# A change to a kernel

A Trainium2 kernel in Tile. Each change is traced through the code before it is run; then its result is given, and at the end why.

## The inputs

From the reference program:

~~~python
D_MODEL = 1024
BATCH = 1
SEQ = 256
DEPTH = 1
CHUNK = 64
EPS = 1e-6
N_BRANCH = 2
CONV_DIM = D_MODEL
CONV_WIDTH = 3
SSM_EXPAND = 2
D_SSM = SSM_EXPAND * D_MODEL
SSM_HEAD_DIM = 64
SSM_HEADS = D_SSM // SSM_HEAD_DIM
SSM_GROUPS = 8
SSM_STATE = 128
SSM_CONV_WIDTH = 4
SSM_CONV_DIM = D_SSM + 2 * SSM_GROUPS * SSM_STATE
DT_MIN = 1e-3
DT_MAX = 1e-1
D_FF = 4 * D_MODEL
N_MOD = 6
HEAD_DIM = 64
FOX_HEADS = 8
DIFF_HEADS = 4
FOX_WIDTH = FOX_HEADS * HEAD_DIM
DIFF_WIDTH = DIFF_HEADS * 2 * HEAD_DIM
MIX_WIDTH = FOX_WIDTH + DIFF_WIDTH
IN_WIDTH = 3 * FOX_WIDTH + FOX_HEADS + 3 * DIFF_WIDTH
D_FF_2 = ((8 * D_MODEL // 3 + 255) // 256) * 256
BLOCK_Q = 128
_drawn_inputs = setup_inputs
def setup_inputs(seed=0):
    out = dict(first_inputs(seed))
    for name, value in second_inputs(seed + 1).items():
        if name != "x":
            out[name + "_2"] = value
    return out
def setup_inputs(seed=0):
    import zlib
    import numpy as np
    out = dict(_drawn_inputs(seed))
    spreads = {}
    factors = {'ssm_conv_b': 8.0,
     'd_skip': 7.037,
     'ssm_norm_w': 3.275,
     'ln1_g_2': 8.0,
     'ln2_g_2': 8.0,
     'b_f_2': 8.0,
     'fox_qk_g_2': 8.0,
     'diff_qk_g_2': 8.0,
     'diff_lam_2': 3.197,
     'diff_norm_g_2': 26.428}
    for name, (base, spread) in spreads.items():
        noise = np.random.default_rng([zlib.crc32(name.encode()), seed]).standard_normal(out[name].shape)
        drawn = base * np.exp(spread * noise) if base else spread * noise
        out[name] = __import__('jax').numpy.asarray(drawn.astype(out[name].dtype))
    for name, factor in factors.items():
        out[name] = (out[name] * factor).astype(out[name].dtype)
    return out
~~~

## The kernel

This version passes the check below. Parts that the changes do not touch are left out, as marked.

~~~python
from contextlib import ExitStack
import concourse.bass as bass
import concourse.tile as tile
from concourse import mybir
from concourse.masks import make_identity
from concourse._compat import with_exitstack
F32 = mybir.dt.float32
F32R = mybir.dt.float32r
AF = mybir.ActivationFunctionType
ALU = mybir.AluOpType
AX = mybir.AxisListType
D = 1024
S = 256
EPS = 1e-6
# ... lines 15 to 20 left out
WH_BUFS = 4
WL_BUFS = 4
# ... lines 23 to 31 left out
def tile_hybrid_blocks(ctx: ExitStack, tc: tile.TileContext, a: dict, out: bass.AP, dbg=None):
    nc = tc.nc
    PSUM = bass.MemoryType.PSUM
    const = ctx.enter_context(tc.tile_pool(name="const", bufs=1))
    raw_p = ctx.enter_context(tc.tile_pool(name="raw", bufs=RAW_BUFS))
    w_p = ctx.enter_context(tc.tile_pool(name="w", bufs=W_BUFS))
# ... lines 38 to 41 left out
    ps_acc = ctx.enter_context(tc.tile_pool(name="psacc", bufs=4, space=PSUM))
    ps_mm = ctx.enter_context(tc.tile_pool(name="psmm", bufs=2, space=PSUM))
# ... lines 44 to 55 left out
    cur = {}
    def phase(name):
        st_ = ExitStack()
        cur["p"] = st_.enter_context(tc.tile_pool(name=name, bufs=1, reuse_waits="tile"))
        return st_
    def lpair(name, dt=F32):
        return cur["p"].tile([128, 2, 256], dt, tag="lp", name=name, bufs=cur["n"])
    def flat(t):
        return t.rearrange("p a b -> p (a b)")
    def split(f, name, mk=None):
        if mk is None:
            h, l, _ = halves(name)
# ... lines 68 to 80 left out
    def do_load():
        i = st["load"]
        ap = units[i][1]
        kk, n = ap.shape[1], ap.shape[2]
# ... lines 85 to 90 left out
    def do_split(part=None):
# ... lines 92 to 96 left out
        if part != 1:
            v = raws.pop(i)
            kk = v.shape[1]
            nn = v.shape[1] * v.shape[2]
            wh = w_p.tile([128, 2048], F32R, tag="wh", name="wh", bufs=WH_BUFS)[:, :nn].rearrange("p (k n) -> p k n", k=kk)
            wl = w_p.tile([128, 2048], F32R, tag="wl", name="wl", bufs=WL_BUFS)[:, :nn].rearrange("p (k n) -> p k n", k=kk)
            for q in range(2):
                sl = slice(q * kk // 2, (q + 1) * kk // 2)
                act(wh[:, sl, :], v[:, sl, :], AF.Copy)
            half_done[i] = (v, wh, wl)
        if part != 0:
            v, wh, wl = half_done.pop(i)
            kk = v.shape[1]
            for q in range(2):
                sl = slice(q * kk // 2, (q + 1) * kk // 2)
                e_ = pool if i < 8 and q == 0 else dve
# ... lines 113 to 128 left out
    def split_by_hand():
        i = st["split"]
        v = raws.pop(i)
        kk, nn = v.shape[1], v.shape[1] * v.shape[2]
        wh = w_p.tile([128, 2048], F32R, tag="wh", name="wh", bufs=WH_BUFS)
        wl = w_p.tile([128, 2048], F32R, tag="wl", name="wl", bufs=WL_BUFS)
# ... lines 135 to 137 left out
        def part(q, eng):
            sl = slice(q * nn // 4, (q + 1) * nn // 4)
# ... lines 140 to 161 left out
        for _, fn in due:
# ... lines 163 to 174 left out
    nhalf = const.tile([128, 8], F32, name="nhalf")
# ... lines 176 to 181 left out
    before = const.tile([128, 128], F32, name="before")
    pool.tensor_scalar(before, tri3[:, 0, :], 1.0, None, op0=ALU.subtract)
    def rstd(ss, n, mul, name):
        ms = const.tile([128, n], F32, tag="ms", name=name + "m", bufs=4)
        rs = const.tile([128, n], F32, tag="rs", name=name + "r", bufs=6)
        dve.tensor_scalar(ms, ss, mul, EPS, op0=ALU.mult, op1=ALU.add)
# ... lines 188 to 200 left out
        ps = aux("adaps")
# ... lines 202 to 205 left out
    def ada_cols_of(blk, sec, rows):
        gate = {1: 0, 2: 2}.get(sec)
# ... lines 208 to 213 left out
        if gate is not None:
            scr = dram_p.tile([2, 512], F32, name=f"gscr{blk}{sec}")
            src = rows.rearrange("(j r) c -> j r c", r=32)[gate : gate + 2, 0, :]
            nc.gpsimd.dma_start(scr, src)
            ada_gate[blk, sec] = scr
    def ada_units(blk, sec):
        w = a["w_ada" if blk == 0 else "w_ada_2"][0]
        def one(k):
            def fn(v):
                if k == 0:
                    ada_acc_start(blk, sec)
                t = acc_tiles[blk, sec]
                for q in range(2):
                    sl = slice(1024 * q, 1024 * q + 1024)
                    dve.scalar_tensor_tensor(t[:, sl], v[:, 0, sl], ada_c[-1][:, 8 * blk + k : 8 * blk + k + 1], t[:, sl],
                                             op0=ALU.mult, op1=ALU.add)
                if k == 7:
                    at(2, lambda: ada_finish(blk, sec))
# ... lines 232 to 243 left out
    for gp in range(4):
        x1_, x2_ = (("gl", 4), ("gl", 5)) if gp == 0 else (("so", 2 * gp - 2), ("so", 2 * gp - 1))
        B_, C_, z0, z1, s0, s1 = ("B", gp), ("C", gp), ("z", 2 * gp), ("z", 2 * gp + 1), ("xs", 2 * gp), ("xs", 2 * gp + 1)
# ... lines 247 to 263 left out
        for _ in range(ada_at.count(idx)):
# ... lines 265 to 281 left out
    for _, c0 in qkv:
# ... lines 283 to 293 left out
    def norm_stats(xt, t, name):
        ss = const.tile([128, 1], F32, tag="ss", name=name + "ss", bufs=4)
        junk = cur["p"].tile([128, D], F32, tag="xn", name="junk", bufs=2)
        act(junk, xt[:, t, :], AF.Square, accum_out=ss)
        return ss
    def to_feature(xn, t, fs, g, sh):
        for kq in range(2):
            ps = aux("tf").rearrange("p (k c) -> p k c", k=4)
            for k in range(4):
                kk = 4 * kq + k
                pe.transpose(ps[:, k, :], xn[:, kk * 128 : (kk + 1) * 128], ident)
            for k in range(4):
                kk = 4 * kq + k
                dst = fs[kk // 2][:, kk % 2, t * 128 : (t + 1) * 128]
# ... lines 308 to 317 left out
    def mod_cols(blk, which, ln):
        if which == 1:
            sh = ada_cols[blk, 0][:, 0:2, :]
            sc = ada_cols[blk, 0][:, 2:4, :]
        else:
            sh = ada_cols[blk, 1][:, 2:4, :]
# ... lines 324 to 327 left out
    NS = 6
# ... lines 329 to 332 left out
    for i, src in enumerate((a["c"][0], a["c_2"][0], a["ln1"][0], a["b_ada"][0, 0:1024], a["b_ada"][0, 1024:2048])):
# ... lines 334 to 346 left out
    r1 = cur["p"].tile([96, 128], F32, tag="r1", name="r1")
# ... lines 348 to 402 left out
    first = [ps_mm.tile([128, 2, 256], F32, tag="mm", name="first") for _ in range(2)]
    first += [ps_acc.tile([128, 2, 256], F32, tag="acc", name="first") for _ in range(NS - 2)]
    gs0 = const.tile([128, 2, 8], F32, name="gs0")
    ac0 = {}
    KP = 5
# ... lines 408 to 417 left out
    def part0(p):
        a0.pop((p, 0))
        v, t = a0.pop((p, 1)), ac0.pop(p)
        ps = aux("adaps")
        for g in range(4):
            l_, r_ = (crep[:, g, :], v[:, KP + g - 4]) if g < 3 else (ones32, t)
# ... lines 424 to 429 left out
        ps = aux("adacs")
# ... lines 431 to 441 left out
        act(f, f, AF.Identity, scale=gs0[:, 1, k : k + 1], bias=gs0[:, 0, k : k + 1])
# ... lines 443 to 446 left out
    def high_w(k):
        v = raws.pop(k)
        wh, wl = (w_p.tile([128, 2048], F32R, tag=n_, name=n_, bufs=4)[:, :1536].rearrange("p (k n) -> p k n", k=3)
                  for n_ in ("wh", "wl"))
        for sl in (slice(1, 3), slice(0, 1)):
            act(wh[:, sl, :], v[:, sl, :], AF.Copy)
        splits[k] = (wh, wl, v)
    def low_w(k):
        wh, wl, v = splits[k]
        for sl in (slice(1, 3), slice(0, 1)):
# ... lines 457 to 460 left out
        for _ in range(n):
            pe.matmul(first[NS - 1].rearrange("p a b -> p (a b)")[:, :256], ident, tri3.rearrange("p a b -> p (a b)")[:, :256],
                      start=True, stop=True)
    def prod0(k, n):
        wh, wl = splits[k]
# ... lines 466 to 473 left out
    uh, ul, _ = zip(*[halves("u") for _ in range(4)])
    n1 = [rstd(norm_stats(x0, t, "n1"), 1, 1.0 / D, "n1") for t in range(2)]
    xns = [scaled(x0, t, n1[t]) for t in range(2)]
    acc0(0, 0)
    acc0(0, 1)
    for t in range(2):
        for kq in range(2):
            ps = aux("tf").rearrange("p (k c) -> p k c", k=4)
            for k in range(4):
                kk = 4 * kq + k
# ... lines 484 to 552 left out
        for dst, src in later_smalls:
# ... lines 554 to 572 left out
    def xk(tiles):
        return lambda k: tiles[k // 2][:, k % 2, :]
    def ws_wide(w, xq, nk, name):
        wh, wl = w
        ps = [ps_mm.tile([128, 2, 256], F32, tag="mm", name=name), aux(name + "j").rearrange("p (i c) -> p i c", i=2)]
# ... lines 578 to 586 left out
    def gather(ps, dst):
        for j in range(2):
            act(dst[:, j, :], ps[j][:, 1, :], AF.Copy)
            dve.tensor_tensor(dst[:, j, :], ps[j][:, 0, :], dst[:, j, :], op=ALU.add)
        return dst
    def ws_unit(w, ps, xh, xl, nk):
        wh, wl = w
        for j in range(2):
            for n, (ww, xx) in enumerate(((wh, xh), (wh, xl), (wl, xh))):
                for k in range(nk):
                    pe.matmul(ps[:, j, :], ww[:, k, j * 128 : (j + 1) * 128], xx(k),
# ... lines 598 to 603 left out
    def small_proj(us, w, name):
        ps = aux(name)
        for k in range(8):
            g = k % 4
            pe.matmul(ps[32 * g : 32 * g + 32, :S], w[:, k, :], xk(us)(k), start=(k < 4), stop=(k >= 4), skip_group_check=True)
        return ps
    def small_sum(part, n, name):
        ps = aux(name)[:, :64].rearrange("p (t n) -> p t n", t=2)
# ... lines 612 to 614 left out
    def tiles(n, name):
        t = flat(cur["p"].tile([128, 2, 256], F32, tag=cur["tmp"], name=name, bufs=cur["n"]))
        return [t[:, 64 * i : 64 * i + 2 * n].rearrange("p (t n) -> p t n", t=2) for i in range(6)]
    def log1p_exp_neg_abs(v, e, d, z, p, q):
        dve.scalar_tensor_tensor(e, v, -1.0, v, op0=ALU.mult, op1=ALU.min)
        act(e, e, AF.Exp)
        dve.tensor_scalar(d, e, 2.0, None, op0=ALU.add)
# ... lines 622 to 627 left out
        for k in (6, 4, 2):
            dve.scalar_tensor_tensor(p, p, LOGC[k], e, op0=ALU.add, op1=ALU.mult)
            dve.scalar_tensor_tensor(q, q, LOGC[k - 1], d if k == 2 else e, op0=ALU.add, op1=ALU.mult)
        dve.scalar_tensor_tensor(p, p, LOGC[0], q, op0=ALU.add, op1=ALU.add)
        dve.tensor_tensor(p, p, z, op=ALU.mult)
    def cums(tok, n, name, ct, scr):
# ... lines 634 to 639 left out
        ch = flat(cur["p"].tile([128, 2, 256], F32, tag=cur["tmp"], name=name + "ch", bufs=cur["n"]))[:n, :S]
        act(ch, pc[:n, 256:512], AF.Copy)
        nc.gpsimd.dma_start(scr, ch)
    def spread(gen, n=1):
        for _ in range(n):
# ... lines 645 to 651 left out
    def do_dt():
        ps = small_proj(us, wdt, "dtps")
# ... lines 654 to 656 left out
        ps = small_sum(part, 32, "dtsum")
        v, e, d, z, p, q = tiles(32, "dt")
        dve.tensor_tensor(v, ps, both(small[:, 0, :]), op=ALU.add)
# ... lines 660 to 662 left out
        dve.scalar_tensor_tensor(dtt, p, 2.0, v, op0=ALU.mult, op1=ALU.add)
# ... lines 664 to 667 left out
    e_p = cur["p"]
    cur["n"] = 17
    cur["tmp"] = "lp"
# ... lines 671 to 677 left out
    def xbc_evac(ps, tile0, dst):
# ... lines 679 to 681 left out
        ps = c
        for j in range(2):
            ti = tile0 + j
            act(v[:, j, :], ps[:, j, :], AF.Identity, scale=cwx[:, 96 + ti : 97 + ti], bias=cbh[:, ti : ti + 1])
        for j in range(2):
            ti = tile0 + j
            for d in range(1, 4):
                wc = cwx[:, 32 * (3 - d) + ti : 32 * (3 - d) + ti + 1]
                dve.scalar_tensor_tensor(v[:, j, d:], ps[:, j, : S - d], wc, v[:, j, d:], op0=ALU.mult, op1=ALU.add)
        th = lpair("th")
        act(th, v, AF.Tanh)
        dve.scalar_tensor_tensor(dst, th, 1.0, v, op0=ALU.add, op1=ALU.mult)
    def ssd1(g):
        bt = b_t[g // 2][:, g % 2, :]
        ct = c_t[g // 2][:, g % 2, :]
        ps = aux("scps")
# ... lines 698 to 706 left out
        for j in range(2):
            e = e_p.tile([128, 2, 384], F32, tag="E", name="E", bufs=4)
            for h in range(2):
                hh = 4 * g + 2 * j + h
                act(e[:, h, 0:256], r[:, 2 * j + h, :], AF.Relu, scale=-1.0, bias=cumt[:, 0, hh : hh + 1])
                act(e[:, h, 256:384], r[:, 2 * j + h, 128:256], AF.Relu, scale=-1.0, bias=cumt[:, 1, hh : hh + 1])
            act(e, e, AF.Exp, scale=-1.0)
            es.append(e)
# ... lines 715 to 724 left out
    def ssd2(g, m, xd):
        ps = aux("yps").rearrange("p (j t) -> p j t", j=2)
# ... lines 727 to 735 left out
        for j in range(2):
            dve.scalar_tensor_tensor(y[:, j, :], x[:, j, :], skc[:, 2 * g + j : 2 * g + j + 1], ps[:, j, :],
                                     op0=ALU.mult, op1=ALU.add)
# ... lines 739 to 741 left out
    def ssd3(g, y2):
        ps = aux("y2t").rearrange("p (t f) -> p t f", t=2)
# ... lines 744 to 746 left out
        ss = const.tile([128, 2], F32, tag="ss2", name="ss2", bufs=2)
        y3 = lpair("y3")
        for t in range(2):
            act(y3[:, t, :], ps[:, t, :], AF.Square, accum_out=ss[:, t : t + 1])
        rs = rstd(ss, 2, 1.0 / (4 * 256), "yn")
        for t in range(2):
            act(y3[:, t, :], ps[:, t, :], AF.Copy, scale=rs[:, t : t + 1])
        at(2, lambda: ssd4(g, y3))
    def ssd4(g, y3):
        ps = aux("y3t").rearrange("p (j t) -> p j t", j=2)
# ... lines 757 to 760 left out
        for j in range(2):
            w = nwh[:, 2 * g + j : 2 * g + j + 1]
            act(h[:, j, :], ps[:, j, :], AF.Copy, scale=w)
            dve.scalar_tensor_tensor(l[:, j, :], ps[:, j, :], w, h[:, j, :].bitcast(F32), op0=ALU.mult, op1=ALU.subtract)
# ... lines 765 to 767 left out
    m_h, m_l = [], []
    gl_p, am_p = [], []
    for idx, (kind, i) in enumerate(plan_a):
# ... lines 771 to 780 left out
        if kind == "so":
            if not ssm_acc:
                ssm_acc = [ps_acc.tile([128, 2, 256], F32, tag="acc", name="ssmacc") for _ in range(4)]
            wh, wl = w
            for q in range(4):
                for j in range(2):
                    for k in range(2):
                        n0 = (2 * q + j) * 128
                        a_h, a_l = wh[:, k, n0 : n0 + 128], wl[:, k, n0 : n0 + 128]
                        xh, xl = yh_t[i][:, k, :], yl_t[i][:, k, :]
                        for n, (l_, r_) in enumerate(((a_h, xh), (a_h, xl), (a_l, xh))):
                            pe.matmul(ssm_acc[q][:, j, :], l_, r_,
                                      start=(i == 0 and j == 0 and k == 0 and n == 0),
                                      stop=(i == 7 and j == 1 and k == 1 and n == 2), skip_group_check=True)
            if i == 7:
                for q in range(4):
                    m = lpair("m")
                    dve.scalar_tensor_tensor(m, gl_t.pop(4 + q), 1.0, ssm_acc[q], op0=ALU.add, op1=ALU.mult)
                    dve.tensor_tensor(m, m, a_t.pop(q), op=ALU.add)
                    h, l = split(m, "m")
                    m_h.append(h)
                    m_l.append(l)
            tick()
            continue
        if idx < 6:
            ps = first[idx]
        elif idx not in (6, 7, 8, 10) and idx < 18:
# ... lines 808 to 812 left out
        elif kind == "co":
            ws_unit(w, ps, xk(yc_h), xk(yc_l), 8)
        else:
            ws_unit(w, ps, xk(uh), xk(ul), 8)
        if kind in ("B", "C", "xs"):
            dst = lpair(kind)
            xbc_evac(ps, {"B": 16, "C": 24, "xs": 0}[kind] + 2 * i, dst)
            {"B": b_t, "C": c_t, "xs": xs_t}[kind][i] = dst
            if kind == "xs" and i in z_t:
                at(1, lambda g=i: ssd1(g))
        elif kind == "z":
            th = lpair("zth")
            act(th, ps, AF.Tanh, scale=0.5)
            zz = lpair("zz")
            dve.scalar_tensor_tensor(zz, th, 1.0, ps, op0=ALU.add, op1=ALU.mult)
# ... lines 828 to 830 left out
        elif kind == "cc":
# ... lines 832 to 834 left out
        elif kind == "cx":
# ... lines 836 to 839 left out
            for j in range(2):
                ti = 2 * i + j
                act(v[:, j, :], pr_[:, j, :], AF.Copy, scale=cw[:, 16 + ti : 17 + ti])
                for d in (1, 2):
                    wc = cw[:, 8 * (2 - d) + ti : 8 * (2 - d) + ti + 1]
                    dve.scalar_tensor_tensor(v[:, j, d:], pr_[:, j, : S - d], wc, v[:, j, d:], op0=ALU.mult, op1=ALU.add)
            cc_t["v"] = v
        elif kind == "cb":
            y = lpair("yc")
            dve.tensor_tensor(y, ps, cc_t.pop("v"), op=ALU.mult)
            yc_h[i], yc_l[i] = split(y, "yc", lpair)
        elif kind == "gl":
            if i >= 2 and i % 2 == 0:
                gl_p[:] = pairs("glth", 2)
            th = gl_p[i % 2] if i >= 2 else lpair("glth")
            act(th, ps, AF.Tanh, scale=0.5)
            gl_t[i] = th
        elif kind == "co":
            if i == 0:
                am_p[:] = pairs("am", 2)
            t = am_p[i] if i < 2 else lpair("am")
            dve.scalar_tensor_tensor(t, gl_t.pop(i), 1.0, ps, op0=ALU.add, op1=ALU.mult)
            a_t[i] = t
# ... lines 863 to 875 stand in the diff
        return [[ps_acc.tile([128, 512], F32, tag="acc", name="tmacc") for _ in range(2)] for _ in range(2)]
    def bphase(name):
        st_ = ExitStack()
        cur["b"] = st_.enter_context(tc.tile_pool(name=name, bufs=1, reuse_waits="tile"))
        return st_
    def gate_rows(blk, sec):
        g = xt_p.tile([128, D], F32, tag="row", name="gate", bufs=2)
        nc.gpsimd.dma_start(g, ada_gate[blk, sec].rearrange("j c -> (j c)").partition_broadcast(128))
        return g
    def tiny(n, name):
        return const.tile([128, n], F32, tag="tiny", name=name, bufs=16)
    def residual(accs, t, gate, x):
        for c in range(2):
            sl = slice(c * 512, (c + 1) * 512)
            tmp = cur["b"].tile([128, 512], F32, tag="rtmp", name="rtmp", bufs=2)
            dve.tensor_tensor(tmp, accs[t][c], gate[:, sl], op=ALU.mult)
            (pool if c == 0 else dve).tensor_tensor(x[:, t, sl], tmp, x[:, t, sl], op=ALU.add)
            yield c, sl
    def square_sum(src, name):
        junk = cur["b"].tile([128, 512], F32, tag="junk", name="junk", bufs=1)
# ... lines 896 to 1028 stand in the diff
        w2, w3 = [get(3), get(3)], []
# ... lines 1030 to 1040 stand in the diff
        for k in range(2 * n):
            pe.transpose(pt[:, k, :], f[:, k * 128 : (k + 1) * 128], ident)
        for i, (h, l) in enumerate(his):
            ts = slice(t * 128, (t + 1) * 128)
            act(h[:, :, ts], pt[:, 2 * i : 2 * i + 2, :], AF.Copy)
            dve.tensor_tensor(l[:, :, ts], pt[:, 2 * i : 2 * i + 2, :], h[:, :, ts].bitcast(F32), op=ALU.subtract)
    xt_p = ctx.enter_context(tc.tile_pool(name="xtok", bufs=1, side="right", reuse_waits="tile"))
    x = xt_p.tile([128, 2, D], F32, name="x")
    nc.sync.dma_start(x, a["x"][0].rearrange("(t p) d -> p t d", p=128))
    bph = bphase("b1")
    gate = gate_rows(0, 1)
    dve.tensor_scalar(gate, gate, 0.5, None, op0=ALU.mult)
    accs = new_acc()
    for i in range(2):
# ... lines 1055 to 1062 stand in the diff
    gate = gate_rows(0, 2)
    fnb = xt_p.tile([128, D], F32, tag="row", name="fnb", bufs=2)
    nc.sync.dma_start(fnb, a["final_norm"].partition_broadcast(128))
    accs = new_acc()
    hid = {}
    def down(i, n):
        h, l = hid.pop(i)
        tm_unit(get(), accs, lambda k: h[:, k, :], lambda k: l[:, k, :], 0, i == 0, i == n - 1)
        tick()
    for i in range(2):
        hid[i] = (lpair("hidh", F32R), lpair("hidl", F32R))
    for t in range(2):
        ps = up_ps[t]
        r, f = flat(lpair("r")), flat(lpair("f"))
        act(r, ps, AF.Relu)
        dve.tensor_tensor(f, r, r, op=ALU.mult)
        to_hid(f, t, [hid[0], hid[1]])
    tick()
    for i in range(2, 16):
        r = gather(ws_wide(get(), u2q, 8, "up"), lpair("r"))
        dve.scalar_tensor_tensor(r, r, 0.0, r, op0=ALU.max, op1=ALU.mult)
        hid[i] = split(r, "hid", lpair)
        tick()
# ... lines 1086 to 1100 stand in the diff
        part = cur["b"].tile([128, 512], F32, tag="junk", name="fgpart", bufs=1)[:, :S]
        act(part, ps[:, :S], AF.Copy)
        return part
    def forget(part):
        ps = small_sum(part, 8, "fgsum")
        v, e, d, z, p, q = (const.tile([128, 2, 8], F32, name=f"fg{i}") for i in range(6))
        dve.tensor_tensor(v, ps, both(bf), op=ALU.add)
        log1p_exp_neg_abs(v, e, d, z, p, q)
        dve.tensor_scalar(v, v, 0.0, None, op0=ALU.min)
        dve.scalar_tensor_tensor(ftok, p, -2.0, v, op0=ALU.mult, op1=ALU.add)
    fs, u3h, u3l, _ = boundary(fns[0], gate, x, 1, 1, col("ln1g2", 8), fns[1], fnb, (forget_part, forget))
    ph.close()
    tick()
    bph.close()
    ada_st.close()
    gate = gate_rows(1, 1)
    ph = phase("attn")
    at_p = cur["p"]
    cur["n"] = 6
    cur["tmp"] = "sm"
# ... lines 1121 to 1128 left out
    dve.tensor_reduce(lsum, lp, axis=AX.X, op=ALU.add)
    act(lsum, lsum, AF.Exp)
    dve.tensor_scalar(lam, lsum[:, 1:2], -1.0, LAM_INIT, op0=ALU.mult, op1=ALU.add)
    dve.tensor_tensor(lam, lam, lsum[:, 0:1], op=ALU.add)
# ... lines 1133 to 1141 left out
    def fox_bias(half):
        rb = nb["rb"]
        for h in range(4 * half, 4 * half + 4):
            dve.scalar_tensor_tensor(nb0[h % 2][:, h // 2, :], rb[:, h, 0:128], fct[:, 0, h : h + 1], fmask[:, 128:256],
                                     op0=ALU.subtract, op1=ALU.subtract)
            dve.scalar_tensor_tensor(rb[:, h, :], rb[:, h, :], fct[:, 1, h : h + 1], fmask,
                                     op0=ALU.subtract, op1=ALU.subtract)
    qkT, vtok = {}, {}
    def norm_qk(nm, ps, t):
        qn = at_p.tile([128, 512], F32, tag="qn", name="qn", bufs=3)
        act(qn, ps, AF.Square)
        ss = const.tile([128, 8], F32, tag="ss8", name="ss8", bufs=2)
        dve.tensor_reduce(ss, qn.rearrange("p (h d) -> p h d", h=8), axis=AX.X, op=ALU.add)
        rs = rstd(ss, 8, 1.0 / 64, "qk")
        dve.tensor_tensor(qn.rearrange("p (h d) -> p h d", h=8), ps.rearrange("p (h d) -> p h d", h=8),
                          rs.unsqueeze(2).to_broadcast([128, 8, 64]), op=ALU.mult)
        gi = {"fq": 0, "fk": 1, "dq": 2, "dk": 3}[nm]
        dst = qkT[nm]
        def tr():
# ... lines 1161 to 1163 left out
            act(dst[:, :, t * 128 : (t + 1) * 128], pt, AF.Copy, scale=gq[:, gi : gi + 1])
        at({"dq": 2, "dk": 2, "fq": 1, "fk": 2}[nm], tr)
    mx_h, mx_l = {}, {}
    def soft(q, k, p0, n, qt, bias):
        w = 128 if qt == 0 else 256
        pss = [aux("lg").rearrange("p (n w) -> p n w", w=w) for _ in range(2)]
        for i in range(n):
            for e in range(2):
                sl = slice(64 * e, 64 * e + 64)
                pe.matmul(pss[e][:, i, :], q[sl, p0 + i, qt * 128 : (qt + 1) * 128], k[sl, p0 + i, 0:w], start=True, stop=True)
        res = []
        for e in range(2):
            s = at_p.tile([128, 512], F32, tag="sm", name="sm", bufs=6).rearrange("p (n w) -> p n w", w=w)
            dve.scalar_tensor_tensor(s, pss[e], 0.125, bias(e), op0=ALU.mult, op1=ALU.subtract)
# ... lines 1178 to 1180 left out
            for i in range(n):
                act(s[:, i, :], s[:, i, :], AF.Exp, bias=mx[:, i : i + 1], accum_out=sm[:, i : i + 1])
            r = const.tile([128, n], F32, tag="rsum", name="rsum", bufs=10)
            dve.reciprocal(r, sm)
            res.append((s, r))
        return res
# ... lines 1187 to 1195 left out
    def fox_soft(key, p0, n, qt):
        bias = (lambda e: nb0[e]) if qt == 0 else (lambda e: nb["rb"][:, 2 * p0 + e : 2 * (p0 + n) : 2, :])
        sr = soft(qkT["fq"], qkT["fk"], p0, n, qt, bias)
        for s_, r_ in sr:
            dve.tensor_tensor(s_, s_, r_.unsqueeze(2).to_broadcast(list(s_.shape)), op=ALU.mult)
        fsm[key] = [s_ for s_, _ in sr]
    def fox_av(hp):
        v, s0, s1 = vtok["fv"], fsm[0], fsm[1 + hp]
        mx_h[hp], mx_l[hp], _ = halves("mx")
        for i in range(2):
            p = 2 * hp + i
            o = ps_mm.tile([128, 512], F32, tag="mm", name="fo")
            pts = [transposed(s0[e][:, p, :], s1[e][:, i, :], "fpt") for e in range(2)]
# ... lines 1209 to 1216 left out
            hh, ll = mx_h[hp][:, i, :], mx_l[hp][:, i, :]
            act(hh, o[:, :256], AF.Copy)
            dve.tensor_tensor(ll, o[:, :256], hh.bitcast(F32), op=ALU.subtract)
    dout = {}
    dmap = {}
    def diff_bias():
# ... lines 1223 to 1225 left out
        for h in range(4):
            dve.scalar_tensor_tensor(dbias[:, h, :], dist, 2.0 ** (-8.0 * (h + 1) / 4), fmask, op0=ALU.mult, op1=ALU.subtract)
        dmap["bias"] = dbias
    def maps(h0, n, qt):
        w = 128 if qt == 0 else 256
        (s1, r1_), (s2, r2_) = soft(qkT["dq"], qkT["dk"], h0, n, qt, lambda e: dmap["bias"][:, h0 : h0 + n, 256 - w :])
        dve.tensor_scalar(r2_, r2_, lam, None, op0=ALU.mult)
        for i in range(n):
            dve.tensor_scalar(s2[:, i, :], s2[:, i, :], r2_[:, i : i + 1], None, op0=ALU.mult)
            dve.scalar_tensor_tensor(s1[:, i, :], s1[:, i, :], r1_[:, i : i + 1], s2[:, i, :],
                                     op0=ALU.mult, op1=ALU.subtract)
        dmap[qt, h0] = s1
    def diff_av(t, hp):
# ... lines 1239 to 1241 left out
        for i in range(2):
# ... lines 1243 to 1247 left out
            ts = at_p.tile([128, 384], F32, tag="pts", name="dpts", bufs=3)
            act(ts[:, : 128 * (t + 1)], pt[:, : 128 * (t + 1)], AF.Copy)
            for k in range(t + 1):
                pe.matmul(dout[t][:, h, :], ts[:, k * 128 : (k + 1) * 128], v[k][:, 128 * h : 128 * h + 128],
                          start=(k == 0), stop=(k == t))
    def diff_out(t):
        if t == 0:
            for hp in range(2):
                mx_h[2 + hp], mx_l[2 + hp], _ = halves("mx")
        o = dout[t]
        ss = const.tile([128, 4], F32, tag="ss4", name="ss4", bufs=2)
        on = at_p.tile([128, 4, 128], F32, tag="qn", name="on", bufs=3)
        for h in range(4):
            act(on[:, h, :], o[:, h, :], AF.Square, accum_out=ss[:, h : h + 1])
        rs = rstd(ss, 4, 1.0 / 128, "dn")
        dve.tensor_tensor(on, o, rs.unsqueeze(2).to_broadcast([128, 4, 128]), op=ALU.mult)
# ... lines 1264 to 1266 left out
        for hp in range(2):
            hh = mx_h[2 + hp][:, :, t * 128 : (t + 1) * 128]
            ll = mx_l[2 + hp][:, :, t * 128 : (t + 1) * 128]
            act(hh, pt[:, 2 * hp : 2 * hp + 2, :], AF.Copy, scale=dng)
            dve.scalar_tensor_tensor(ll, pt[:, 2 * hp : 2 * hp + 2, :], dng, hh.bitcast(F32), op0=ALU.mult, op1=ALU.subtract)
    T = {}
    for i, (nm, v_) in enumerate((
            ("bias", 2), ("cum", 3),
            ("m0", 5), ("m1", 6), ("m2", 7),
# ... lines 1276 to 1278 left out
            ("s0", 11), ("s1", 11))):
        T[nm] = v_
    at(T["bias"], diff_bias)
    at(T["cum"], lambda: cums(ftok, 8, "fcum", fct, fscr))
    at(T["m0"], lambda: maps(0, 4, 0))
    at(T["m1"], lambda: maps(0, 2, 1))
    at(T["m2"], lambda: maps(2, 2, 1))
    at(T["a00"], lambda: diff_av(0, 0))
    at(T["a01"], lambda: diff_av(0, 1))
    at(T["o0"], lambda: diff_out(0))
    at(T["a10"], lambda: diff_av(1, 0))
    at(T["rb"], load_rb)
    at(T["a11"], lambda: diff_av(1, 1))
    at(T["nb0"], lambda: fox_bias(0))
    at(T["nb1"], lambda: fox_bias(1))
    at(T["o1"], lambda: diff_out(1))
    at(T["s0"], lambda: fox_soft(0, 0, 4, 0))
    at(T["s1"], lambda: fox_soft(1, 0, 2, 1))
    QB = 25
    for qi, (nm, _) in enumerate(qkv):
        if qi == 0:
            ps = dq_ps
        else:
            ps = [(ps_mm.tile([128, 512], F32, tag="mm", name=nm) if QB >> qi & 1 else
                   ps_acc.tile([128, 512], F32, tag="acc", name=nm)) for _ in range(2)]
# ... lines 1304 to 1310 stand in the diff
            v = [flat(t) for t in pairs(nm, 2)] if nm == "fv" else [
                at_p.tile([128, 512], F32, tag="dv", name=nm, bufs=2) for _ in range(2)]
            for t in range(2):
                act(v[t], ps[t], AF.Copy)
            vtok[nm] = v
        else:
            qkT[nm] = at_p.tile([128, 4, S], F32, tag=nm, name=nm)
            for t in range(2):
                norm_qk(nm, ps[t], t)
        tick()
    accs = new_acc()
    tm_unit(get(), accs, xk(mx_h), xk(mx_l), 4, True, False)
    tick()
    fox_soft(2, 2, 2, 1)
    fox_av(0)
    tm_unit(get(), accs, xk(mx_h), xk(mx_l), 6, False, False)
    tick()
    drain()
    fox_av(1)
# ... lines 1330 to 1337 stand in the diff
    ph = phase("mlp2")
    cur["n"] = 14
    accs = new_acc()
    hid[0] = (lpair("hidh", F32R), lpair("hidl", F32R))
    for t in range(2):
        ps = gu_ps[t]
        tmp = flat(lpair("gu"))
        act(tmp[:, 0:256], ps[:, 0:256], AF.Tanh, scale=0.5)
        dve.scalar_tensor_tensor(tmp[:, 0:256], tmp[:, 0:256], 1.0, ps[:, 0:256], op0=ALU.add, op1=ALU.mult)
        dve.tensor_tensor(tmp[:, 256:512], ps[:, 256:512], tmp[:, 0:256], op=ALU.mult)
        to_hid(tmp[:, 256:512], t, [hid[0]])
    tick()
    for i in range(1, 11):
        w = get()
        v = gather(ws_wide(w, u4q, 8, "gate"), lpair("gv"))
        th = lpair("gth")
        act(th, v, AF.Tanh, scale=0.5)
        sg = lpair("sg")
        dve.scalar_tensor_tensor(sg, th, 1.0, v, op0=ALU.add, op1=ALU.mult)
        tick()
        w = get()
        f = gather(ws_wide(w, u4q, 8, "up2"), lpair("hid"))
        dve.tensor_tensor(f, f, sg, op=ALU.mult)
        hid[i] = split(f, "hid", lpair)
# ... lines 1362 to 1365 left out
    for t in range(2):
        for c, sl in residual(accs, t, gate, x):
            nc.sync.dma_start(out[0, t * 128 : (t + 1) * 128, sl], x[:, t, sl])
# ... lines 1369 to 1374 left out
def kernel(**inputs):
# ... lines 1376 to 1387 left out
    for i, (shape, dtype) in enumerate(_OUTS):
        dt = _mybir.dt.from_np(_np.dtype(dtype))
        outs.append(nc.dram_tensor(f"out_{i}_dram", shape, dt, kind="ExternalOutput").ap())
# ... lines 1391 to 1394 left out
~~~

## The check

Each version is built for the chip and then run in the instruction-level simulator with its race detector on. The run must end, and the outputs must be finite and agree with the reference within bounds. A version can fail by a data race, a semaphore race, a deadlock, NaN or inf, wrong values, a read of memory that it has not written, or a refusal by the build. The simulator fills memory that was never written with NaN and refuses most reads of bytes that still belong to an earlier tile. Tile gives a tile its slot at its first write; tiles of one tag take their slots in the order in which the code first writes them, while other ready work may be reordered; a deadlock over slots is found when the kernel is built.

## Change 1, to the kernel above

~~~diff
--- before.py
+++ after.py
@@ -863,13 +863,13 @@
         tick()
     drain()
     ph.close()
-    def tm_unit(w, accs, xh, xl, k0, first, last, ts=(0, 1)):
+    def tm_unit(w, accs, xh, xl, k0, first, last, ts=(0, 1), cs=(0, 1)):
         wh, wl = w
         for t in ts:
             for kk in range(2):
                 lh, ll = xh(k0 + kk)[:, t * 128 : (t + 1) * 128], xl(k0 + kk)[:, t * 128 : (t + 1) * 128]
                 for n, (l_, ww) in enumerate(((lh, wh), (lh, wl), (ll, wh))):
-                    for c in range(2):
+                    for c in cs:
                         pe.matmul(accs[t][c], l_, ww[:, kk, c * 512 : (c + 1) * 512],
                                   start=(first and kk == 0 and n == 0), stop=(last and kk == 1 and n == 2))
     def new_acc():
@@ -896,133 +896,156 @@
         ss = tiny(1, name)
         act(junk, src, AF.Square, accum_out=ss)
         return ss
-    def mean_eps(ss, name):
-        m0, m1 = tiny(1, name + "0"), tiny(1, name + "1")
-        dve.tensor_scalar(m0, ss[0], 1.0 / D, EPS, op0=ALU.mult, op1=ALU.add)
-        dve.tensor_scalar(m1, ss[1], 1.0 / D, m0, op0=ALU.mult, op1=ALU.add)
-        return m1
     def boundary(last, gate, x, blk, which, ln, first, fnb=None, extra=None):
         g, sh = mod_cols(blk, which, ln)
         fs = pairs("f", 4)
         hs, ls, hl = zip(*[halves("fs") for _ in range(4)])
-        srcs, xns, s1, s2, ms, rss = [None, None], [None, None], [[], []], [[], []], [None, None], [None, None]
-        def res(t, c):
+        srcs, xns, s1, s2, rss, r1s = ([None, None] for _ in range(6))
+        tmps = {}
+        def res(t, c, step):
             sl = slice(c * 512, (c + 1) * 512)
             e_ = pool if c == 0 and t == 1 else dve
-            if c == 0:
-                srcs[t] = x[:, t, :] if fnb is None else cur["b"].tile([128, D], F32, tag="xq", name="xq", bufs=2)
-            tmp = cur["b"].tile([128, 512], F32, tag="rtmp", name="rtmp", bufs=2)
-            dve.tensor_tensor(tmp, accs[t][c], gate[:, sl], op=ALU.mult)
-            e_.tensor_tensor(x[:, t, sl], tmp, x[:, t, sl], op=ALU.add)
-            if fnb is not None:
+            if step == 0:
+                if c == 0:
+                    srcs[t] = x[:, t, :] if fnb is None else cur["b"].tile([128, D], F32, tag="xq", name="xq", bufs=2)
+                    s1[t], s2[t] = tiny(2, "s1"), tiny(2, "s2")
+                tmps[t, c] = cur["b"].tile([128, 512], F32, tag="rtmp", name="rtmp", bufs=2)
+                dve.tensor_tensor(tmps[t, c], accs[t][c], gate[:, sl], op=ALU.mult)
+            elif step == 1:
+                e_.tensor_tensor(x[:, t, sl], tmps[t, c], x[:, t, sl], op=ALU.add)
+            elif fnb is not None:
                 e_.tensor_tensor(srcs[t][:, sl], x[:, t, sl], fnb[:, sl], op=ALU.mult)
         def sq(t, c):
             sl = slice(c * 512, (c + 1) * 512)
-            s1[t].append(square_sum(x[:, t, sl], "s1"))
-            if fnb is not None:
-                s2[t].append(square_sum(srcs[t][:, sl], "s2"))
-        def stat(t):
-            m = mean_eps(s1[t], "m")
-            ms[t] = m
-            if fnb is not None:
-                e0, e1, m = tiny(1, "e0"), tiny(1, "e1"), tiny(1, "me")
-                dve.tensor_scalar(e0, ms[t], EPS, None, op0=ALU.mult)
-                dve.tensor_scalar(e1, s2[t][0], 1.0 / D, e0, op0=ALU.mult, op1=ALU.add)
-                dve.tensor_scalar(m, s2[t][1], 1.0 / D, e1, op0=ALU.mult, op1=ALU.add)
-            rss[t] = tiny(1, "rs")
-            pool.tensor_tensor(rss[t], m, nhalf[:, :1], op=ALU.pow)
+            for v, s in ((x[:, t, :], s1), (srcs[t], s2))[: 1 if fnb is None else 2]:
+                junk = cur["b"].tile([128, 512], F32, tag="junk", name="junk", bufs=1)
+                act(junk, v[:, sl], AF.Square, accum_out=s[t][:, c : c + 1])
+        def stat(t, c):
+            a, b = s1[t][:, c : c + 1], s2[t][:, c : c + 1]
+            if c == 0:
+                rss[t] = tiny(3, "rs")
+                r1s[t] = tiny(2, "r1")
+                dve.tensor_scalar(r1s[t][:, 0:1], a, D * EPS, None, op0=ALU.add)
+                if fnb is not None:
+                    dve.tensor_scalar(rss[t][:, 0:1], a, EPS, D * EPS * EPS, op0=ALU.mult, op1=ALU.add)
+                    dve.tensor_tensor(rss[t][:, 0:1], rss[t][:, 0:1], b, op=ALU.add)
+            else:
+                if fnb is None:
+                    dve.tensor_tensor(rss[t][:, 1:2], a, r1s[t][:, 0:1], op=ALU.add)
+                else:
+                    dve.scalar_tensor_tensor(rss[t][:, 0:1], a, EPS, rss[t][:, 0:1], op0=ALU.mult, op1=ALU.add)
+                    dve.tensor_tensor(rss[t][:, 1:2], b, rss[t][:, 0:1], op=ALU.add)
+                pool.tensor_tensor(rss[t][:, 2:3], rss[t][:, 1:2], nhalf[:, :1], op=ALU.pow)
         def norm(t, kq):
             if kq == 0:
                 xns[t] = cur["b"].tile([128, D], F32, tag="xn", name="xn", bufs=2)
             sl = slice(kq * 512, (kq + 1) * 512)
-            dve.tensor_scalar(xns[t][:, sl], srcs[t][:, sl], rss[t], None, op0=ALU.mult)
+            dve.tensor_scalar(xns[t][:, sl], srcs[t][:, sl], rss[t][:, 2:3], D ** 0.5, op0=ALU.mult, op1=ALU.mult)
         def tf(t, kq):
             ps = aux("tf").rearrange("p (k c) -> p k c", k=4)
             for k in range(4):
                 pe.transpose(ps[:, k, :], xns[t][:, (4 * kq + k) * 128 : (4 * kq + k + 1) * 128], ident)
             return ps
-        def mod(t, p, ps):
-            for j in (1, 0):
-                kk = 2 * p + j
-                dst = fs[p][:, j, t * 128 : (t + 1) * 128]
-                if j:
-                    act(dst, ps[:, kk % 4, :], AF.Identity, scale=g[:, kk : kk + 1], bias=sh[:, kk : kk + 1])
-                else:
-                    dve.tensor_scalar(dst, ps[:, kk % 4, :], g[:, kk : kk + 1], sh[:, kk : kk + 1], op0=ALU.mult, op1=ALU.add)
+        def mod(t, kk, ps, eng, dst=None):
+            dst = (fs if dst is None else dst)[kk // 2][:, kk % 2, t * 128 : (t + 1) * 128]
+            src = ps[kk // 4][:, kk % 4, :]
+            if eng is dve:
+                dve.tensor_scalar(dst, src, g[:, kk : kk + 1], sh[:, kk : kk + 1], op0=ALU.mult, op1=ALU.add)
+            else:
+                act(dst, src, AF.Identity, scale=g[:, kk : kk + 1], bias=sh[:, kk : kk + 1])
         def high(t, p):
             ts = slice(t * 128, (t + 1) * 128)
             act(hs[p][:, :, ts], fs[p][:, :, ts], AF.Copy)
-        def low(t, p):
+        def low(t, *ps_):
             ts = slice(t * 128, (t + 1) * 128)
-            dve.tensor_tensor(ls[p][:, :, ts], fs[p][:, :, ts], hs[p][:, :, ts].bitcast(F32), op=ALU.subtract)
-        def feature(t, ps, between):
-            for p in range(4):
-                mod(t, p, ps[p // 2])
-                if p > 0:
+            for p in ps_:
+                dve.tensor_tensor(ls[p][:, :, ts], fs[p][:, :, ts], hs[p][:, :, ts].bitcast(F32), op=ALU.subtract)
+        def mods(t, ps):
+            for j in range(2):
+                mod(t, j, ps, act, hs)
+                mod(t, j, ps, dve)
+            for p in (1, 2, 3):
+                mod(t, 2 * p + 1, ps, act)
+                mod(t, 2 * p, ps, dve)
+                if p > 1:
                     high(t, p - 1)
-                if p > 1:
-                    low(t, p - 2)
-                    between(p - 2)
             high(t, 3)
-            low(t, 2)
-            low(t, 3)
         def final(t):
             if fnb is not None:
-                r1 = tiny(1, "r1")
-                pool.tensor_tensor(r1, ms[t], nhalf[:, :1], op=ALU.pow)
-                dve.tensor_scalar(x[:, t, :], srcs[t], r1, None, op0=ALU.mult)
+                a, r = s1[t][:, 1:2], r1s[t]
+                pool.tensor_tensor(r[:, 0:1], a, r[:, 0:1], op=ALU.add)
+                pool.tensor_tensor(r[:, 1:2], r[:, 0:1], nhalf[:, :1], op=ALU.pow)
+                dve.tensor_scalar(x[:, t, :], srcs[t], r[:, 1:2], D ** 0.5, op0=ALU.mult, op1=ALU.mult)
         u = (hs, ls)
-        def mid(i):
-            if i == 1:
-                res(1, 1)
-            if i == 1:
-                sq(1, 0)
         with tc.manual_schedule():
-            last(0, 0)
-            last(0, 1)
-            res(0, 0)
-            res(0, 1)
+            last(0, 0, 0)
+            last(0, 1, 0)
+            for step in range(3):
+                res(0, 0, step)
             sq(0, 0)
+            stat(0, 0)
+            last(0, 0, 1)
+            last(0, 1, 1)
+            for step in range(3):
+                res(0, 1, step)
             sq(0, 1)
-            stat(0)
-            last(1, 0)
-            last(1, 1)
+            stat(0, 1)
+            last(1, 0, 0)
+            last(1, 1, 0)
+            last(1, 0, 1)
+            res(1, 0, 0)
             norm(0, 0)
             norm(0, 1)
-            res(1, 0)
+            for step in (1, 2):
+                res(1, 0, step)
             ps = [tf(0, kq) for kq in range(2)]
-            feature(0, ps, mid)
+            last(1, 1, 1)
+            mods(0, ps)
+            first(0, 0, False, u)
+            first(0, 1, False, u)
+            sq(1, 0)
+            stat(1, 0)
+            for step in range(3):
+                res(1, 1, step)
             sq(1, 1)
-            stat(1)
-            final(0)
-            first(0, 0, u)
+            low(0, 0, 1)
+            stat(1, 1)
+            low(0, 2)
             norm(1, 0)
             norm(1, 1)
-            n0 = 2 if fnb is not None else 0
-            first(0, 1, u, 0, n0)
+            low(0, 3)
+            first(0, 0, True, u)
             ps = [tf(1, kq) for kq in range(2)]
-            first(0, 1, u, n0, 8)
-            feature(1, ps, lambda i: None)
+            first(0, 1, True, u)
+            mods(1, ps)
+            first(1, 0, False, u)
+            first(1, 1, False, u)
             f2 = split_by_hand()
+            low(1, 0, 1)
             for q in range(4):
                 f2(q, None)
+                if q == 0:
+                    low(1, 2, 3)
                 f2(q, dve)
+            final(0)
             final(1)
             if blk == 0:
                 ccol2 = const.tile([128, 16], F32, name="ccol2")
                 dve.tensor_copy(ccol2, ccol)
                 ada_c.append(ccol2)
-            first(1, 0, u)
+            first(1, 0, True, u)
             more = extra[0](fs) if extra else None
-            first(1, 1, u)
+            first(1, 1, True, u)
             if extra:
                 extra[1](more)
         return fs, hs, ls, hl
-    def tm_first(w, i, ps, u, t, k0, k1):
+    def passes(low, lh, ll, wh, wl):
+        return ((2, ll, wh),) if low else ((0, lh, wh), (1, lh, wl))
+    def tm_first(w, i, ps, u, t, low):
         wh, wl = w
-        for k in range(k0, k1):
+        for k in range(8):
             lh, ll = (xk(v)(k)[:, t * 128 : (t + 1) * 128] for v in u)
-            for n, (l_, ww) in enumerate(((lh, wh), (lh, wl), (ll, wh))):
+            for n, l_, ww in passes(low, lh, ll, wh, wl):
                 pe.matmul(ps[:, i * 256 : (i + 1) * 256], l_, ww[:, k, :], start=(i == 0 and k == 0 and n == 0),
                           stop=(i == 1 and k == 7 and n == 2), skip_group_check=True)
     def around(last, first):
@@ -1030,11 +1053,11 @@
         skip_ada()
         ahead(2)
         drain()
-        def fn(t, i, u, k0=0, k1=8):
+        def fn(t, i, low, u):
             if len(w3) <= i:
                 w3.append(take())
-            first(w3[i], t, i, u, k0, k1)
-        return (lambda t, i: last(w2[i], t, i)), fn
+            first(w3[i], t, i, u, low)
+        return (lambda t, i, c: last(w2[i], t, i, c)), fn
     def to_hid(f, t, his):
         n = len(his)
         pt = aux("hidt").rearrange("p (k c) -> p k c", k=4)
@@ -1055,8 +1078,8 @@
         tm_unit(get(), accs, xk(m_h), xk(m_l), 2 * i, i == 0, False)
         tick()
     up_ps = [ps_mm.tile([128, 512], F32, tag="mm", name="up0") for _ in range(2)]
-    fns = around(lambda w, t, i: tm_unit(w, accs, xk(m_h), xk(m_l), 4 + 2 * i, False, i == 1, (t,)),
-                 lambda w, t, i, u, k0, k1: tm_first(w, i, up_ps[t], u, t, k0, k1))
+    fns = around(lambda w, t, i, c: tm_unit(w, accs, xk(m_h), xk(m_l), 4 + 2 * i, False, i == 1, (t,), (c,)),
+                 lambda w, t, i, u, low: tm_first(w, i, up_ps[t], u, t, low))
     _, u2h, u2l, u2q = boundary(fns[0], gate, x, 0, 2, col("ln2", 8), fns[1])
     ph = phase("mlp1")
     cur["n"] = 9
@@ -1086,15 +1109,16 @@
         down(i - 2, 16)
     cur.pop("raw", None)
     dq_ps = [ps_mm.tile([128, 512], F32, tag="mm", name="dq") for _ in range(2)]
-    def qkv_half(ps, w, kb, t, u, k0=0, k1=4):
+    def qkv_half(ps, w, kb, t, u, *lows):
         wh, wl = w
-        for k in range(k0, min(k1, 4)):
-            kk = 4 * kb + k
-            lh, ll = (xk(v)(kk)[:, t * 128 : (t + 1) * 128] for v in u)
-            for n, (l_, ww) in enumerate(((lh, wh), (lh, wl), (ll, wh))):
-                pe.matmul(ps[t], l_, ww[:, k, :], start=(kk == 0 and n == 0), stop=(kk == 7 and n == 2))
-    fns = around(lambda w, t, i: tm_unit(w, accs, xk([hid[14 + i][0]]), xk([hid[14 + i][1]]), 0, False, i == 1, (t,)),
-                 lambda w, t, i, u, k0, k1: qkv_half(dq_ps, w, i, t, u, k0, k1))
+        for low in lows:
+            for k in range(4):
+                kk = 4 * kb + k
+                lh, ll = (xk(v)(kk)[:, t * 128 : (t + 1) * 128] for v in u)
+                for n, l_, ww in passes(low, lh, ll, wh, wl):
+                    pe.matmul(ps[t], l_, ww[:, k, :], start=(kk == 0 and n == 0), stop=(kk == 7 and n == 2))
+    fns = around(lambda w, t, i, c: tm_unit(w, accs, xk([hid[14 + i][0]]), xk([hid[14 + i][1]]), 0, False, i == 1, (t,), (c,)),
+                 lambda w, t, i, u, low: qkv_half(dq_ps, w, i, t, u, low))
     ftok = const.tile([128, 2, 8], F32, name="ftok")
     def forget_part(fs):
         ps = small_proj(fs, wfg, "fgps")
@@ -1304,7 +1328,7 @@
             for kb in range(2):
                 w = get()
                 for t in range(2):
-                    qkv_half(ps, w, kb, t, (u3h, u3l))
+                    qkv_half(ps, w, kb, t, (u3h, u3l), False, True)
                 if kb == 0:
                     tick()
         if nm in ("fv", "dv"):
@@ -1330,8 +1354,8 @@
     ph.close()
     bph = bphase("b3")
     gu_ps = [ps_mm.tile([128, 512], F32, tag="mm", name="gu0") for _ in range(2)]
-    fns = around(lambda w, t, i: tm_unit(w, accs, xk(mx_h), xk(mx_l), 2 * i, False, i == 1, (t,)),
-                 lambda w, t, i, u, k0, k1: tm_first(w, i, gu_ps[t], u, t, k0, k1))
+    fns = around(lambda w, t, i, c: tm_unit(w, accs, xk(mx_h), xk(mx_l), 2 * i, False, i == 1, (t,), (c,)),
+                 lambda w, t, i, u, low: tm_first(w, i, gu_ps[t], u, t, low))
     _, u4h, u4l, u4q = boundary(fns[0], gate, x, 1, 2, col("ln2g2", 8), fns[1])
     gate = gate_rows(1, 2)
     dve.tensor_scalar(gate, gate, 0.5, None, op0=ALU.mult)
~~~

### Trace

1. Hunks in diff order.
 - `tm_unit` gains `cs=(0, 1)`, which limits the `accs[t][c]` banks written.
 - `mean_eps` goes. `boundary` gets stepped `res`, two-column `s1`/`s2`, three-column `rss` and two-column `r1s` under tag "tiny". `mod` may write `hs` directly. `mods`, `low` and the manual order are rewritten.
 - `passes` is new. `tm_first` splits into high and low passes over `ps[:, i*256:...]`.
 - `fn` and the `last` lambda take `low` and `c`. The three `around` calls follow, for `up_ps`, `dq_ps` and `gu_ps`.
 - `qkv_half` takes `*lows`, and the qkv loop passes `False, True`.

2. Do the argument orders agree? `first(0, 0, False, u)` enters `fn(t, i, low, u)`, which calls `first(w3[i], t, i, u, low)`. The lambdas are `lambda w, t, i, u, low`, and they pass on `u, t, low` to `tm_first(w, i, ps, u, t, low)` and `t, u, low` to `qkv_half(ps, w, kb, t, u, *lows)`. `last(0, 1, 0)` reaches `last(w2[i], t, i, c)` and then `tm_unit(..., False, i == 1, (t,), (c,))`, where the eighth and ninth parameters are `ts` and `cs`. All line up. `len(w3) <= i` holds on the first call for i=0 and for i=1, and later calls reuse the entries.

3. Is every product of the last units still formed once? For t=0 the calls are (i,c) = (0,0), (1,0), (0,1), (1,1). For t=1 they are (0,0), (1,0), (0,1), and (1,1) after `tf(0, *)`. Each runs kk=0,1 by three products into `accs[t][c]`. `first` is False, so nothing restarts. `stop` falls at i=1, kk=1, n=2, which is the final matmul of each bank. `res(0, 0, 0)` follows (1,0) for t=0. `res(0, 1, 0)` follows its two calls. `res(1, 0, 0)` follows `last(1, 1, 0)`. `res(1, 1, 0)` comes after `last(1, 1, 1)`. The four accumulators are separate 2 KiB tiles, hence separate banks. The count closes.

4. Bits in `up_ps[t]`: two column halves share a bank. `first(0, 0, False)` issues n=0 at k=0 with start, clearing the bank's bits. `first(0, 1, False)` writes columns 256:512 without start, where the bits are clear, so it overwrites. `first(0, 0, True)` and `first(0, 1, True)` then emit only `(2, ll, wh)` and add. The only start in the bank is i=0, k=0, n=0. The PSUM page of the Trainium skill gives exactly this idiom: `first_mm` on the first matmul only, with disjoint columns. Stop falls at i=1, k=7, n=2, last in the order. The t=1 order is 0F, 1F, 0T, 1T, the same.

5. Could `dq_ps` restart midway? Start needs `kk == 0 and n == 0`, which only kb=0 with low False meets. Boundary order per t: kb0 False, kb1 False, kb0 True, kb1 True; the stop is kk=7, n=2 at the very end. In the later loop kb=0 runs False then True, and kb=1 runs False then True. The start is at kk=0 and the stop at kk=7, n=2. `passes` returns indices 0,1 or 2, never a second 0. Closed.

6. Statistics without `fnb`. The old value was (s/D + EPS)^-0.5. Now `r1s[:, 0:1] = a0 + D*EPS`, `rss[:, 1:2] = a1 + r1s0`, then pow gives (s + D·EPS)^-0.5. `norm` multiplies by `D ** 0.5` = 32. With s = 1024 this gives about 1/32 × 32 = 1. Equal.

7. With `fnb`: the old m was s2/D + EPS(s1/D + EPS). Times D that is s2 + EPS·s1 + D·EPS². Column 0: `a*EPS + D*EPS*EPS`, plus `b`; at c=1 `a*EPS + rss0`, then `b + rss0` into column 1. Each half-sum is counted once. `final` forms a1 + (a0 + D·EPS), pow, times 32, matching the old `r1`. Without `fnb`, `final` does nothing, so adding a1 twice cannot arise; with `fnb`, `stat` at c=1 never changes `r1s`.

8. Unwritten columns? `sq(t, c)` writes column c of `s1` and, with `fnb`, of `s2`, before `stat(t, c)`. Column 0 of `rss` is read only in the `fnb` branch, where c=0 wrote it. `rss[:, 2:3]` is written by the pow before `norm`. Without `fnb`, `s2[t]` is sliced but no instruction writes or reads it, so it never takes a slot. `accum_out` to a column slice has the form that `ssd3` uses: one fp32 result per partition.

9. Slots of "tiny": each boundary makes s1, s2, rss, r1s for two t, eight tiles against `bufs=16`. The width grows from 4 to 12 bytes, inside a 32-byte pad. "rtmp" has two: (0,0) is consumed by step 1 before (1,0) is written, and (0,1) before (1,1). "junk" has one: each tile's only use is the Square that writes it; `fgpart` comes later. "xq" and "xn" still have two each.

10. Is `hs[0]` whole? `mods` for j=0,1 does `mod(t, j, ps, act, hs)`, an Identity from `ps[0][:, j, :]` into F32R, and `mod(t, j, ps, dve)` into `fs[0]`. For p=1,2,3 both halves of `fs[p]` are written; `high` runs for 1 (at p=2), 2 (at p=3) and 3 after the loop. No pair is missed. ScalarE rounds scale and bias once where VectorE works in two operations, so `hs[0]` may be rounded from a value one ulp apart. `low` subtracts the stored `hs` from `fs`, so the sum still returns `fs`. Error absorbed.

11. Both engines read one PSUM bank of `ps`. The skill page on PSUM calls even read against read a collision on one bank and quadrant. Dependency tracking orders any same-bank pair of two engines within a tensor, and the block writes no semaphores of its own.

12. Are lows ready? For t=0: `low(0, 0, 1)`, `low(0, 2)`, `low(0, 3)` precede `first(0, 0, True, u)`. For t=1: `low(1, 0, 1)`, and `low(1, 2, 3)` at q=0, precede `first(1, 0, True, u)`. The False passes read only `lh`, although `ll` is sliced. `first(0, 0, False)` follows all of `mods(0)`.

13. Can the fixed order block? TensorE meets `tf(0)` before `last(1, 1, 1)`. `tf(0)` needs `norm(0, *)`, which needs `stat(0, 1)` and hence `last(0, *, 1)`, earlier in the queue. Pool meets `res(1, 0, 1..2)` after VectorE's `res(1, 0, 0)`, which needs only issued matmuls. `res(1, 1, 0)` stands after `mods(0)` and waits on `last(1, 1, 1)`, earlier than the first products. Should `hs` or `fs` need slots that the operands of `last` held, that last read precedes `mods(0)`. For weights: w2 and w3 make four of `WH_BUFS = 4`. `split_by_hand` writes a fifth after all w2 reads have been issued. Its inner lines and the body of `take` are left out, but their place relative to w2's last read is safe. The two `tf(1)` tiles follow all reads of the first two. No cycle.

14. Operands: `rss[t][:, 2:3]` as pointer with immediate 32.0 is one [P,1] scalar and an fp32 immediate, legal on VectorE. The pool operations touch only SBUF. In `res`, pool at t=1, c=0 reads `tmps` and `x`, never PSUM. `final` overwrites `x` after the Squares read it, and `srcs` is a separate "xq" tile there. The printed lines show no remaining caller of `mean_eps`.

15. Nothing found fails. The riskiest new access is the high-only pass reading `hs[0]` written straight from PSUM, with the low pass added later into an open group. It is closed by `mod(t, j, ps, act, hs)` for both j, and by the single start condition `i == 0 and k == 0 and n == 0`. The remaining doubt is slot pressure in lines left out. The forecast is that the version passes.

Verdict before the run: it passes the check (chance of passing: 87 in 100).

### Result

The version passed the check. It also gave the right result on a Trainium2 chip.

## Why change 1 passed

A near version read memory that it had not written, or went out of bounds:

~~~text
RuntimeError: Attempt to read data for sbuf tensor fs_4820 (id: 532) accessed memory that's potentially conflicting with
  - m_4695 (line 47, id: 506)
~~~

From that version to this one:

~~~diff
--- before.py
+++ after.py
@@ -1011,9 +1011,9 @@
             low(0, 0, 1)
             stat(1, 1)
-            first(0, 0, True, u)
             low(0, 2)
             norm(1, 0)
             norm(1, 1)
             low(0, 3)
+            first(0, 0, True, u)
             ps = [tf(1, kq) for kq in range(2)]
             first(0, 1, True, u)
~~~

The easiest place to break is where the low-half pass starts. `tm_first` runs `for k in range(8)` on every call. With `low` true, `passes` returns only `((2, ll, wh),)`, so `first(0, 0, True, u)` reads the t=0 columns of all four `ls` tiles, `ls[0]` to `ls[3]`.

Inside `tc.manual_schedule()` each engine keeps its written order, and Tile adds the waits that the data needs. Here `low(0, 0, 1)`, `low(0, 2)` and `low(0, 3)` all stand before `first(0, 0, True, u)`, so every `ls` half has its writer first.

The near version issued that call straight after `stat(1, 1)`, with only `ls[0]` and `ls[1]` written. At k=4 the matmul takes `ls[2]`, which `low(0, 2)` had not yet written. Its message names a read of `fs_4820` conflicting with `m_4695`. `halves("fs")` makes both `hs` and `ls`, and the t=0 columns of `hs` were all written by `mods(0, ps)`. The bytes read are therefore those of an `ls` half, likely `ls[2]`, last held by an "m" tile. Moving the call below `low(0, 3)` is the only difference.

The rule is that bytes which a tile has not yet written still belong to the earlier tile, and the simulator refuses most reads of them. It comes from the check's statement and the message.

The trace in hindsight. The forecast was right. Step 12 decided it: it lists `low(0, 0, 1)`, `low(0, 2)`, `low(0, 3)` before `first(0, 0, True, u)`, the exact order that the near version broke. Step 15 names another access as riskiest, the `hs[0]` write from PSUM and the open group, though step 12 had already closed the real one.

Step 13 rested on left-out lines for the inner body of `split_by_hand`, for `take` and for the slots of `hs` and `fs`. Step 15 left slot pressure open. The passing build and run settle those doubts for this version, and the chip result agrees with the PSUM accounting of steps 4 and 5.

To carry over. When a matmul group is split into high and low passes in a hand-fixed order, list every tile that each pass's k loop reads, and check that all of their writers stand before that pass, not only the writers for its first k.
